# A change to a kernel

A Trainium2 kernel in raw Bass. Each change is traced through the code before it is run; then its result is given, and at the end why.

## The inputs

From the reference program:

~~~python
D_MODEL = 1024
BATCH = 1
SEQ = 256
DEPTH = 1
CHUNK = 64
ATT_HEADS = 8
HEAD_DIM = 64
ATT_WIDTH = ATT_HEADS * HEAD_DIM
LRU_WIDTH = D_MODEL - ATT_WIDTH
LRU_BLOCKS = 8
LRU_BLOCK_DIM = LRU_WIDTH // LRU_BLOCKS
CONV_WIDTH = 4
LRU_C = 8.0
Q_BLOCK = 128
N_GROUPS = 4
EXPERTS_PER_GROUP = 8
TOP_K_INNER = 2
D_EXPERT = 256
RMS_EPS = 1e-6
IN_SIZES = (ATT_WIDTH, ATT_WIDTH, ATT_WIDTH, ATT_HEADS, LRU_WIDTH, LRU_WIDTH)
IN_COLS = sum(IN_SIZES)
DEPTH_2 = 4
N_MIXERS = 3
D_FF = 2816
NORM_EPS = 1e-6
HALF_STEP = 0.5
ML_HEADS = 4
ML_DQK = D_MODEL // 8
ML_DV = D_MODEL // 4
ML_CHUNK = 64
ML_CONV = 4
ML_GATE_CAP = 15.0
ML_IN = 2 * ML_HEADS * ML_DQK + 2 * ML_HEADS * ML_DV + 2 * ML_HEADS
RW_HEAD = 64
RW_HEADS = D_MODEL // RW_HEAD
RW_LORA_W = 64
RW_LORA_A = 64
RW_LORA_G = 128
RW_LN_EPS = 64e-5
RT_HEADS = 4
RT_DK = D_MODEL // RT_HEADS
RT_DV = 2 * RT_DK
RT_CHUNK = 128
RT_ROPE_BASE = 10000.0
RT_IN = 2 * RT_HEADS * RT_DK + 2 * RT_HEADS * RT_DV
F32 = jnp.float32
def setup_inputs(seed=0):
    out = dict(first_inputs(seed))
    for name, value in second_inputs(seed + 1).items():
        if name != "x":
            out[name + "_2"] = value
    return out
def setup_inputs(seed=0):
    import zlib
    import numpy as np
    out = dict(_drawn_inputs(seed))
    spreads = {}
    factors = {'b_a': 8.0, 'b_x': 4.278, 'b_group': 2.821}
    for name, (base, spread) in spreads.items():
        noise = np.random.default_rng([zlib.crc32(name.encode()), seed]).standard_normal(out[name].shape)
        drawn = base * np.exp(spread * noise) if base else spread * noise
        out[name] = jnp.asarray(drawn.astype(out[name].dtype))
    for name, factor in factors.items():
        out[name] = (out[name] * factor).astype(out[name].dtype)
    return out
~~~

## The kernel

This version passes the check below. Parts that the changes do not touch are left out, as marked.

~~~python
from contextlib import ExitStack
import concourse.bass as bass
import numpy as np
from concourse import mybir
F32, F32R, I32 = mybir.dt.float32, mybir.dt.float32r, mybir.dt.int32
ACT, ALU = mybir.ActivationFunctionType, mybir.AluOpType
AX = mybir.AxisListType.X
P, T, D = 128, 256, 1024
KT, TT = D // P, T // P
RING, BANKS = 3, 4
PW = 256
EPS = 1e-6
# ... lines 13 to 22 left out
RW_HEADS, RW_N, RW_CHUNK = 16, 64, 64
# ... lines 24 to 74 left out
class Counts:
# ... lines 76 to 86 left out
        self.sums = 0
# ... lines 88 to 98 left out
    def crossed(self):
# ... lines 100 to 121 left out
def block_kernel(nc, d, out, consts, decays):
    ctx = ExitStack()
    with ctx:
        def sem(name):
            return ctx.enter_context(nc.semaphore(name))
# ... lines 127 to 179 left out
        bank_all, acc_all = (ctx.enter_context(nc.psum_tensor(f"{x}_all", [P, BANKS * 512], F32)) for x in ("bank", "acc"))
        bank, acc = ([x[:, i * 512:i * 512 + 512] for i in range(BANKS)] for x in (bank_all, acc_all))
# ... lines 182 to 198 left out
        turned = sem("turned")
# ... lines 200 to 226 left out
        def C(name, rows=P):
# ... lines 228 to 232 left out
        ident = C("ident")
# ... lines 234 to 242 left out
        def row_view(slot, rows=P, tiles=2):
# ... lines 244 to 293 left out
        def pe_wide_tok(pe, banks, slot, half):
            for t in range(TT):
                for k in range(KT // 2):
                    w, tok, x = slice(k * 2 * PW, k * 2 * PW + 2 * PW), slice(t * P, t * P + P), half * KT // 2 + k
# ... lines 298 to 303 left out
        def pe_narrow(pe, n, a, cols, tok, wait=None):
# ... lines 305 to 315 left out
        def pe_rows(pe, slot, k0, start, hi=mix_hi, lo=mix_lo):
            for k in range(2):
                for t in range(TT):
                    for half in range(2):
                        w, tok = slice(k * D + half * 512, k * D + half * 512 + 512), slice(t * P, t * P + P)
# ... lines 321 to 323 left out
        def pe_last_rows(pe, panels, ready, between=None):
            for t in range(TT):
                tok = slice(t * P, t * P + P)
# ... lines 327 to 347 left out
        def pe_project(pe, c, panels, columns, first=0, **more):
# ... lines 349 to 357 left out
        def act_high(act, c, t, scale, dst=act_hi):
            for j in range(KT // 2):
                act.wait_ge(turned, 8 * c.norms + 4 * t + j + 1)
# ... lines 361 to 368 left out
        def act_cross(act, c, g=None, dst=act_hi, low=True, late=True, home=None, deferred=False):
# ... lines 370 to 384 left out
            def spread(t):
                act.wait_ge(x_rstd, 2 * c.x_stats + t + 1)
                act.activation(diag[:, t, :], ident, ACT.Copy, scale=rstd[:, 2 + t:3 + t]).then_inc(diag_ready, 1)
# ... lines 388 to 436 left out
        def act_load(act, c, g):
            def spread(t):
                act.wait_ge(x_rstd, t + 1)
                act.activation(diag[:, t, :], ident, ACT.Copy, scale=rstd[:, 2 + t:3 + t]).then_inc(diag_ready, 1)
            def high(t):
                for j in range(KT // 2):
                    act.wait_ge(turned, 4 * t + max(j + 1, 4 * t * (j // 2)))
# ... lines 444 to 464 left out
        def dve_lower(dve, c, t, scale):
            for j in range(KT // 2):
                dve.wait_ge(norm_hi, 8 * c.norms + 4 * t + j + 1)
                for m in range(2):
                    k, tok = 2 * j + m, slice(t * P, t * P + P)
# ... lines 470 to 554 left out
        def dve_load(dve, c, g):
            def lower(t):
                for j in range(KT // 2):
                    dve.wait_ge(norm_hi, 4 * t + max(j + 1, 4 * t * (j // 2)))
                    for k in (2 * j, 2 * j + 1):
                        tok = slice(t * P, t * P + P)
# ... lines 561 to 616 left out
        def pe_turn(pe, c, t, low=True, quarter=None, n=None):
# ... lines 618 to 620 left out
            for k in range(KT):
# ... lines 622 to 634 left out
                if k % 2:
                    last.then_inc(turned, 1)
# ... lines 637 to 647 left out
            def wait(k):
                if k % 2 == 0:
                    pe.wait_ge(normed, 8 * (c.lows - 1) + 4 * t + k // 2 + 1)
            return wait
        def pe_half(pe, b, weights, t, wait=None, between=None):
            for k in range(KT):
# ... lines 654 to 657 left out
                w, tok = slice(k * PW, k * PW + PW), slice(t * P, t * P + P)
# ... lines 659 to 661 left out
        def pe_half_part(pe, b, weights, t, low):
            for k in range(KT):
                dst, w, tok = bank[b][:, t * PW:t * PW + PW], slice(k * PW, k * PW + PW), slice(t * P, t * P + P)
# ... lines 665 to 689 left out
        def pe_load(pe, c):
            p, n = c.p, c.n
            first, second = ((w_hi[:, q % RING, :], w_lo[:, q % RING, :]) for q in (p, p + 1))
            for t in range(TT):
                pe.wait_ge(diag_ready, t + 1)
                for k in range(KT):
                    last = pe.matmul(turn_place(c, t, k), X[:, t, k * P:k * P + P], diag[:, t, :], start=True, stop=True)
                    if k % 2:
                        last.then_inc(turned, 1)
# ... lines 699 to 943 left out
        for name, (first, rows) in VEC.items():
# ... lines 945 to 982 left out
        def pe_setup(pe):
# ... lines 984 to 990 left out
            pe.matmul(acc[3][:, 0:MIX_ROWS], rows_in[0:MIX_ROWS, 0, :], ident[0:MIX_ROWS, 0:MIX_ROWS], start=True,
# ... lines 992 to 997 left out
            def done(self, ins, key, rep=0):
                assert self.count == rep * self.size + self.at[key], (key, self.count)
                self.count += 1
                ins.then_inc(self.sem, 1)
            def wait(self, eng, key, rep=0):
                eng.wait_ge(self.sem, rep * self.size + self.at[key] + 1)
# ... lines 1004 to 1019 left out
        A_EV += [("turn", h) for h in range(4)] + [("scores", h) for h in range(4, 8)] + [("values", 0), ("values", 1)]
        A_EV += [("turn", 4), ("turn", 5), ("out", 0), ("values", 2), ("turn", 6), ("turn", 7), ("out", 1), ("values", 3)]
# ... lines 1022 to 1059 left out
        def pool_att(pool, c):
# ... lines 1061 to 1070 left out
            for odd, key in enumerate(("even", "odd")):
                rows = slice(0, ATT_HEADS) if odd else slice(64, 64 + ATT_HEADS)
                pick = ident[rows, (0 if odd else 64) + odd:(0 if odd else 64) + ATT_HEADS:2]
# ... lines 1074 to 1088 left out
        def pe_att(pe, c):
# ... lines 1090 to 1092 left out
            for j in range(VEC_TILES):
                last = pe.transpose(acc[0][:, j * P:j * P + P], rows_in[:, j, :], ident)
# ... lines 1095 to 1098 left out
            def done(last):
                last.then_inc(tensor_done, 1)
# ... lines 1101 to 1105 left out
            def scores(h):
# ... lines 1107 to 1113 left out
                for t, cols, at in ((1, T, 0), (0, P, T)):
                    pe.matmul(acc[h % 4][:, at:at + cols], qz[:, h, t * P:t * P + P], kz[:, h, 0:cols], start=True, stop=False)
                    last = pe.matmul(acc[h % 4][:, at + cols - P:at + cols], ident, C("neg_qk"), start=False, stop=True)
                done(last)
            def turn(h):
                b = result("turn", h)
                att_dve.wait(pe, ("probs", h))
                for j3, src in enumerate((T, 0, P)):
                    last = pe.transpose(b[:, j3 * P:j3 * P + P], probs[:, h % 4, src:src + P], ident)
                done(last)
            def values(pair):
                b = result("values", pair)
                for h2 in range(2):
                    head = 2 * pair + h2
                    wait_evacuated(pe, N["turn", head])
                    dst = b[64 * h2:64 * h2 + 64, :]
                    v = slice(64 * head, 64 * head + 64)
                    pe.matmul(dst[:, 0:T], v_tok[:, 0, v], probs_T[:, head % 4, 0:T], start=True, stop=False)
                    last = pe.matmul(dst[:, P:T], v_tok[:, 1, v], probs_T[:, head % 4, T:384], start=False, stop=True)
                done(last)
# ... lines 1134 to 1169 left out
            values(0)
            values(1)
# ... lines 1172 to 1174 left out
            values(2)
# ... lines 1176 to 1178 left out
            values(3)
            def ready(i):
                pe.wait_ge(lo_made, c.p + 13 + i)
                for pair in (2 * i, 2 * i + 1):
                    wait_evacuated(pe, N["values", pair])
            pe_last_rows(pe, [((c.p + 12 + i) % RING, mix_hi, mix_lo, 2 * i) for i in range(2)], ready)
            att_moved(c)
        def act_att(act, c):
# ... lines 1187 to 1229 left out
            def turned_copy(h):
                if h >= 4:
                    act.wait_ge(tensor_done, E["values", (h - 4) // 2])
                read(copy(probs_T[:, h % 4, :], got("turn", h)[:, 0:384]), "turn", h)
            def high(pair):
                att_act.done(copy(mix_hi[:, pair, :], got("values", pair)[:, 0:T]), ("high", pair))
# ... lines 1236 to 1297 left out
        def dve_att(dve, c):
# ... lines 1299 to 1338 left out
            def low(pair):
                att_act.wait(dve, ("high", pair))
                read(dve.tensor_tensor(mix_lo[:, pair, :], bank[N["values", pair] % BANKS][:, 0:T],
                                       mix_hi[:, pair, :].bitcast(F32), ALU.subtract), "values", pair)
# ... lines 1343 to 1442 left out
        HALF = P // 2
# ... lines 1444 to 1504 left out
        def pe_moe(pe, c):
            N, E = moe_places(c)
            parts, outs = moe_banks(c)
# ... lines 1508 to 1520 left out
            c.crossed()
# ... lines 1522 to 1525 left out
            def part(*key):
                return parts[MOE_USE[key] % 2]
# ... lines 1528 to 1534 left out
            def gather(r, half, b):
                cols = HALF if r == 3 else P
                pe.wait_ge(take_made, SPARSE.index(r) + 1)
# ... lines 1538 to 1555 left out
            for i, ranks in enumerate(((0, 1), (2,))):
                b = result("back", i)
                for j, r in enumerate(ranks):
                    for t in range(TT):
                        last = pe.transpose(b[:, j * T + t * P:j * T + t * P + P], moe_slot[:, r, t, :], ident)
                last.then_inc(tensor_done, 1)
            pe.wait_ge(router, 3)
            for j in range(4):
                b = result("share", j)
                for h in range(2):
                    e = 2 * j + h
                    for t in range(TT):
                        last = pe.matmul(b[:, h * T + t * P:h * T + t * P + P], combine[:, t, e:e + 1].to_broadcast([P, P]),
                                         ident, start=True, stop=True)
# ... lines 1570 to 1601 left out
            def turn(i):
                rows = HALF if EXEC[i][0] == 3 else P
                pe.wait_ge(product_ready, MOE_NTH[i])
                for m in range(2):
                    last = pe.transpose(part("G", i)[:, m * rows:m * rows + rows], gated[0:rows, i % 2, m * P:m * P + P],
                                        ident[0:rows, 0:rows])
# ... lines 1608 to 1611 left out
            def half_rows(i, half):
                r, e = EXEC[i]
                slot = MOE_PAN["D", i] % RING
                if half == 0:
                    rows_ready(i)
                    if e == 0:
                        s = SPARSE.index(r)
# ... lines 1619 to 1640 left out
            def scatter(s):
                r, last_one = SPARSE[s], s == 2
                for t in range(TT):
                    for half in range(2):
                        if t == 0:
                            pe.wait_ge(out_lo, 2 * s + half + 1)
                        to, cols = moe_back[:, r - 1, t * P:t * P + P], slice(half * 512, half * 512 + 512)
                        pe.matmul(acc[2 * t + half][:, :], to, moe_xhi[:, r - 1, cols], start=False, stop=False)
                        last = pe.matmul(acc[2 * t + half][:, :], to, moe_xlo[:, r - 1, cols], start=False, stop=last_one)
# ... lines 1650 to 1672 left out
        def act_moe(act, c):
# ... lines 1674 to 1676 left out
            parts, outs = moe_banks(c)
# ... lines 1678 to 1690 left out
            def part(*key):
                return parts[MOE_USE[key] % 2]
# ... lines 1693 to 1733 left out
            for i, (r, e) in enumerate(EXEC):
# ... lines 1735 to 1740 left out
                if i > 2:
                    ahead("D", i - 3)
                    if i - 3 in LAST_OF.values():
# ... lines 1744 to 1761 left out
        def dve_moe(dve, c):
# ... lines 1763 to 1766 left out
            parts, outs = moe_banks(c)
# ... lines 1768 to 1772 left out
            def first_of_max(dst, values, top_, width, rev, r):
                own(dve.tensor_tensor(dst, values, over(top_, TT, width), ALU.is_ge))
# ... lines 1775 to 1792 left out
            def part(*key):
                return parts[MOE_USE[key] % 2]
            def gather(r, half, b):
# ... lines 1796 to 1798 left out
                for j in range(4):
                    k = 4 * half + j
                    x = slice(k * P, k * P + cols)
                    to = moe_xhi[:, r - 1, k * P + HALF:k * P + P] if r == 3 else moe_xlo[:, r - 1, x]
                    last = dve.scalar_tensor_tensor(to, b[:, j * cols:j * cols + cols], vecs[:, g + k:g + k + 1],
# ... lines 1804 to 1904 left out
            def hidden_lo(i):
# ... lines 1906 to 1913 left out
                to = mix_hi[:, x, HALF:P] if r == 3 else mix_lo[:, x, 0:P]
                dve.tensor_tensor(to, part("G", i)[:, 0:2 * rows].rearrange("p (a b) -> p a b", a=2),
# ... lines 1916 to 1918 left out
            def outputs(i):
                r = EXEC[i][0]
                for half in range(2):
                    cols = slice(half * 512, half * 512 + 512)
                    dve.wait_ge(out_hi, 2 * SPARSE.index(r) + half + 1)
                    dve.tensor_tensor(moe_xlo[:, r - 1, cols], outs[half][:, :], moe_xhi[:, r - 1, cols].bitcast(F32),
                                      ALU.subtract).then_inc(out_lo, 1)
            for i in range(EXPERTS):
# ... lines 1927 to 1929 left out
                if i > 2:
                    ahead("D", i - 3)
                    if i - 3 in LAST_OF.values():
# ... lines 1933 to 1953 left out
        def final_crossed(c):
            c.crossed()
# ... lines 1956 to 2012 left out
        def dve_final(dve, c):
# ... lines 2014 to 2024 left out
            def scaled(t):
                dve.wait_ge(x_rstd, 2 * c.x_stats + t + 1)
                dve.wait_ge(x_summed_act, 2 * c.x_stats + t + 1)
                dve.wait_ge(turned, 8 * c.norms + 4 * t + 4)
# ... lines 2029 to 2129 left out
        def pe_ml(pe, c, r):
# ... lines 2131 to 2135 left out
            def done(last):
                last.then_inc(tensor_done, 1)
# ... lines 2138 to 2146 left out
            def decays(h):
                b = acc[h]
                for at, cols in ((0, T), (T, P)):
                    pe.matmul(b[:, at:at + cols], ident[:, h:h + 1].to_broadcast([P, P]), ml_nM[:, T - cols:T],
                              start=True, stop=False)
                    last = pe.matmul(b[:, at:at + P], ident, C("neg_st"), start=False, stop=True)
# ... lines 2153 to 2168 left out
            for t in range(TT):
                last = pe.matmul(b[0:4, t * P:t * P + P], ml_g[:, t, :], ident, start=True, stop=True)
# ... lines 2171 to 2174 left out
            for t in range(TT):
                last = pe.matmul(b[:, 4 * t:4 * t + 4], ml_nM[:, t * P:t * P + P], ident[:, 0:4], start=True, stop=True)
# ... lines 2177 to 2215 left out
            for j in range(4):
# ... lines 2217 to 2221 left out
                for m in range(2):
                    for t in range(TT):
                        k = 2 * j + m
                        last = pe.transpose(b[:, m * T + t * P:m * T + t * P + P], scratch[:, t, k * P:k * P + P], ident)
# ... lines 2226 to 2449 left out
        rt_dve = Steps("rt_dve", ["angle", "swapped"] + [f"rot{j}" for j in range(8)] + [f"S{h}" for h in range(4)]
# ... lines 2451 to 2483 left out
        def pe_rt(pe, c):
# ... lines 2485 to 2489 left out
            def done(last):
                last.then_inc(tensor_done, 1)
# ... lines 2492 to 2518 left out
            def turn(h):
                rt_dve.wait(pe, f"scaled{h}")
                for i in range(2):
                    b = result("turn", h, i)
                    for m in range(2):
                        for t in range(TT):
                            at = h % 2 * RT_DV + (2 * i + m) * P
                            last = pe.transpose(b[:, m * T + t * P:m * T + t * P + P], scratch[:, t, at:at + P], ident)
# ... lines 2527 to 2626 left out
        def dve_rt(dve, c):
# ... lines 2628 to 2650 left out
            def swapped():
                rt_act.wait(dve, "sin")
                own(dve.tensor_copy(rt_sc[:, 0, :], rt_cs[:, 1, :]))
                rt_dve.done(dve.tensor_copy(rt_sc[:, 1, :], rt_cs[:, 0, :]), "swapped")
                rt_dve.wait(dve, "swapped")
# ... lines 2656 to 2704 left out
            swapped()
# ... lines 2706 to 2750 left out
        L, CHUNKS = RW_CHUNK, T // RW_CHUNK
        (rw_s0,) = layout("rw_low", ("s0", [P, 8, T]), at=scratch_at)
        (rw_g,) = layout("rw_gate", ("g", [P, 8, T]), at=scratch_at + 8192)
        rw_hxr, rw_k, rw_v, rw_a, rw_w, rw_tmp, rw_end, rw_norm, rw_mean, rw_var, rw_ka = layout(
            "rw", ("hxr", [P, 3, 8, T]), ("k", [P, 8, T]), ("v", [P, 8, T]),
            ("a", [P, 8, T]), ("w", [P, 8, T]), ("tmp", [P, 2, 512]), ("end", [P, 8, CHUNKS]), ("norm", [P, TT, 16]),
            ("mean", [P, CHUNKS, 8]), ("var", [P, CHUNKS, 8]), ("ka", [P, 8]))
        rw_lora_hi = nc.alloc_sbuf_tensor_at("rw_lora_hi", [P, 3, T], F32R, offset=work0 + 7 * 8192)
        rw_lora_lo = nc.alloc_sbuf_tensor_at("rw_lora_lo", [P, 3, T], F32R, offset=gain_at)
        rw_h, rw_xx, rw_r = (rw_hxr[:, j, :, :] for j in range(3))
        rw_lora = rw_w[:, 0:3, :]
        rw_bonus, rw_ak, rw_rb, rw_rk = layout("rwm", ("bonus", [P, 8, T]), ("ak", [P, CHUNKS, 512]),
                                               ("rb", [P, 8, T]), ("rk", [P, 8, T]), at=act_at)
        (rw_S,) = layout("rws", ("S", [P, 2, 512]), at=gain_at)
        chunked = lambda a: a[:, :, :].rearrange("p (c x) t -> p c (x t)", c=CHUNKS)
# ... lines 2766 to 2778 left out
        RW_EV += [(x, ch) for ch in range(CHUNKS) for x in ("A", "V2", "K", "B2", "K2")]
        for l in range(1, 6):
            RW_EV += [(x, ch, l) for x in "ZU" for ch in range(CHUNKS)]
        for ch in range(CHUNKS):
# ... lines 2783 to 2787 left out
        RW_RES = {k: j for j, k in enumerate(k for k in RW_EV if k[0] not in ("A", "K", "rhs", "S", "Z"))}
        rw_L = [rw_tmp[:, 0, :], rw_tmp[:, 1, :], rw_S[:, 0, :], rw_S[:, 1, :]]
        RW_PAIR = {"A": slice(0, 2 * 512), "K": slice(2 * 512, 4 * 512)}
        def rw_pair(x, i):
            return acc_all[:, RW_PAIR[x]].rearrange("p (k i s) -> p k i s", i=2, s=RW_N)[:, :, i, :]
        RW_PARTS = {ch: [(ch,)] if ch < 3 else [(3, 0), (3, 1)] for ch in range(CHUNKS)}
        RW_DVE = ["xx"] + [("kprime", j) for j in range(4)] + ["kk", "b+", "a-", "prod", "tilde", "bonus"] + [(x, ch) for ch in range(CHUNKS) for x in ("A", "K", "Y0")]
        for l in range(1, 5):
            RW_DVE += [("Y", ch, l) for ch in range(CHUNKS)]
        for ch in range(CHUNKS):
            RW_DVE += [("low", ch - 3)] * (ch >= 3)
            RW_DVE += [("centre", ch - 1), ("var", ch - 1)] * (ch >= 1)
            RW_DVE += [("out", 1), ("low", 1), ("scale", 2)] if ch == 3 else [("S", ch, 0), ("S", ch, 1)]
            RW_DVE += [("scale", ch - 1)] * (1 <= ch < 3) + [("out", 0)] * (ch == 2)
        RW_DVE += [("centre", 3, 0), ("centre", 3, 1), ("var", 3, 0), ("var", 3, 1), ("out", 2)]
        RW_DVE += [("scale", 3, 0), ("scale", 3, 1), ("low", 2), ("out", 3, 0), ("low", 3, 0), ("out", 3, 1), ("low", 3, 1)]
        rw_dve = Steps("rw_dve", RW_DVE)
        RW_ACT = [("m", j) for j in range(4)] + ["e+", "end", "e-", "fill"] + [("Z", ch, l) for l in range(1, 6) for ch in range(CHUNKS)]
        for ch in range(CHUNKS):
            RW_ACT += [("rhs", ch, 0), ("rhs", ch, 1)] + [("square", ch - 1)] * (ch >= 1) + [("high", ch - 2)] * (ch >= 2)
        RW_ACT += [("square", 3, 0), ("square", 3, 1), ("high", 2), ("high", 3, 0), ("high", 3, 1)]
        rw_act = Steps("rw_act", RW_ACT)
        rw_pool = Steps("rw_pool", ["ka", "norm", "bonus"] + [("rstd", *p) for ch in range(CHUNKS) for p in RW_PARTS[ch]])
        def rw_places(c):
            return {k: c.n + j for k, j in RW_RES.items()}, {k: c.e + j for k, j in RW_DONE.items()}
        def rw_moved(c):
            c.p += 14; c.n += len(RW_RES); c.e += len(RW_EV)
        def rw_set(x):
            return (mix_hi, mix_lo) if RW_MIXES.index(x) % 2 else (act_hi, act_lo)
        def rw_mix(x):
            return rw_a if x in "ka" else rw_s0
        def rw_cols(part):
            return (0, 8) if len(part) == 1 else (4 * part[1], 4 * part[1] + 4)
        def sp_rw(sp, c):
            w = d["rw_w_rkv_2"][0].rearrange("i (k p) c -> i p k c", p=P)
            def project(x, i):
                for j in range(4):
                    p = c.p + RW_PAN[x] + j
                    sp_panel(sp, p, p % RING, [(col_view(p % RING), w[i, :, :, j * PW:j * PW + PW])])
            project("k", 1)
            p = c.p + RW_PAN["l1"]
            v = col_view(p % RING)
            sp.wait_ge(lo_made, p - (RING - 1))
            sp.dma_start(v[:, :, 64:128], d["rw_a1_2"][0].rearrange("(k p) c -> p k c", p=P)).then_inc(rw_extra, 16)
# ... lines 2832 to 2845 left out
        def pe_rw(pe, c):
            pe_cross(pe, c, low=False)
            N, E = rw_places(c)
            def B(*key):
                pe_result_free(pe, N[key])
                return bank[N[key] % BANKS]
            def done(last):
                last.then_inc(tensor_done, 1)
            def mix_ready(x):
                i = RW_MIXES.index(x)
                def wait(k):
                    if k % 2 == 0:
                        pe.wait_ge(rw_mlow, 4 * i + k // 2 + 1)
                return wait
            def project(x, panels=range(4)):
                hi, lo = rw_set(x)
                for j in panels:
                    p = c.p + RW_PAN[x] + j
                    pe.wait_ge(lo_made, p + 1)
                    B(x, j)
# ... lines 2866 to 2869 left out
            for x in "wag":
                b = B("l1", x)
# ... lines 2872 to 2879 left out
            b = B("sum")
# ... lines 2881 to 2889 left out
            for i, x in enumerate("wag"):
                pe.wait_ge(rw_lora_low, i + 1)
                for j in range(4):
                    b = B("l2", x, j)
# ... lines 2894 to 2899 left out
            rw_pool.wait(pe, "norm")
            for j in range(4):
                b = B("norm", j)
                for m in range(2):
                    for t in range(TT):
                        k = 2 * j + m
                        for par in range(2):
                            last = pe.matmul(b[64 * par:64 * par + 64, m * T + t * P:m * T + t * P + P],
                                             rw_norm[:, t, 2 * k + par:2 * k + par + 1].to_broadcast([P, RW_N]), ident,
                                             start=True, stop=True)
                done(last)
            project("r", range(1, 4))
            project("v")
            rw_dve.wait(pe, "prod")
            for j in range(4):
                b = B("bonus", j)
                done(pe.matmul(b[:, :], C("head_ones"), rw_s0[:, 2 * j:2 * j + 2, :].rearrange("p a t -> p (a t)"),
                               start=True, stop=True))
            def each(k0=0, k1=8):
# ... lines 2919 to 2939 stand in the diff
                    if l == 1:
                        rw_dve.wait(pe, ("A", 3) if ch < 2 else ("K", 3))
                    rw_dve.wait(pe, ("Y", ch, l - 1) if l > 1 else ("Y0", ch))
                    for k, rows in each():
                        last = pe.matmul(acc[ch][rows, k * L:k * L + L], rw_L[ch][rows, k * L:k * L + L], rw_xx[rows, k, tok],
                                         start=True, stop=True)
                    done(last)
                for ch in range(CHUNKS):
                    b = B("U", ch, l)
                    rw_act.wait(pe, ("Z", ch, l))
                    for k, rows in each():
# ... lines 2951 to 2960 stand in the diff
                return lambda rows, k: a[rows, ch, k * L:k * L + L]
            def chunk_of(a, ch):
                return lambda rows, k: a[rows, k, ch * L:ch * L + L]
            def small(a):
                return lambda rows, k: a[rows, k * L:k * L + L]
            def state(ch):
                return lambda rows, k: rw_S[rows, ch % 2, k * L:k * L + L]
            def turn(*part):
                b = B("turn", *part)
                rw_dve.wait(pe, ("scale", *part))
                k0, k1 = rw_cols(part)
                for k, rows in each(k0, k1):
                    last = pe.matmul(b[rows, k * L:k * L + L], rw_Y[rows, part[0], k * L:k * L + L], ident[rows, rows],
                                     start=True, stop=True)
                done(last)
# ... lines 2976 to 2988 stand in the diff
                    rw_act.wait(pe, ("rhs", ch, half))
                    for k, rows in each(4 * half, 4 * half + 4):
                        last = pe.matmul(b[rows, k % 4 * L:k % 4 * L + L], rw_inv[rows, ch, k * L:k * L + L],
                                         rw_rhs[rows, k * L:k * L + L], start=True, stop=True)
                    done(last)
                if ch >= 2:
# ... lines 2995 to 3001 stand in the diff
                        done(parts(half, acc[2 + half], chunk_of(rw_a, ch), small(rw_u), False, True))
                for half in range(2):
                    last = parts(half, y[half], chunk_of(rw_rb, ch), small(rw_u), False, ch == 0)
                    if ch:
                        last = parts(half, y[half], chunk_of(rw_r, ch), state(ch), False, True)
                    done(last)
# ... lines 3008 to 3014 stand in the diff
                rw_dve.wait(pe, ("low", 3, j // 2) if t else ("low", 1))
                for half in halves:
                    for k in range(2):
                        w = slice(k * D + half * 512, k * D + half * 512 + 512)
                        w_high, w_low = (w_hi[:, p % RING, w], w_lo[:, p % RING, w]) if j < 3 else (a[:, w] for a in home_of(RW_HOME))
                        last = split_product(pe, acc[2 * t + half][:, :], mix_hi[:, 2 * j + k, tok], mix_lo[:, 2 * j + k, tok],
                                             w_high, w_low, j == t and k == 0, j == 3 and k == 1)
                    if j == 3:
                        last.then_inc(tensor_done if t == half == 1 else acc_done, 1)
                return last
            rw_act.wait(pe, ("rhs", 3, 1))
            out_rows(0, 0)
            turn(2)
            out_rows(1, 0)
            turn(3, 0)
            turn(3, 1)
            out_rows(2, 0)
            done(out_rows(1, 1))
            done(out_rows(0, 1))
# ... lines 3034 to 3041 left out
        def act_rw(act, c):
# ... lines 3043 to 3051 left out
            def high(x, quarters=range(4)):
                i = RW_MIXES.index(x)
# ... lines 3054 to 3072 left out
            def k_copies(j):
                b = got("k", j)
                act.activation(rw_k[:, 2 * j:2 * j + 2, :], b[:, :].rearrange("p (m t) -> p m t", m=2), ACT.Copy)
                for m in range(2):
                    k = 2 * j + m
                    act.activation(rw_v[:, k, :], b[:, m * T:m * T + T], ACT.Copy, scale=V("k_k", k))
# ... lines 3079 to 3087 left out
            def blend(j):
                if j >= 2:
                    rw_dve.wait(act, ("kprime", j - 2))
# ... lines 3091 to 3093 left out
                for m in range(2):
                    k = 2 * j + m
                    last = act.activation(rw_tmp[:, j % 2, m * T:m * T + T], rw_a[:, k, :], ACT.Identity, scale=V("k_a", k),
# ... lines 3097 to 3124 left out
            second("a", rw_a, "a0")
# ... lines 3126 to 3137 left out
            rw_dve.wait(act, "xx")
# ... lines 3139 to 3141 left out
            rw_act.done(act.activation(rw_end[:, :, :], rw_w[:, :, L - 1::L], ACT.Exp, scale=-KAPPA), "end")
# ... lines 3143 to 3148 left out
            rw_dve.wait(act, "kk")
            for j in range(4):
                b = got("v", j)
                read(act.activation(rw_v[:, 2 * j:2 * j + 2, :], b[:, :].rearrange("p (m t) -> p m t", m=2), ACT.Copy),
                     "v", j)
                ahead(13 + j, E["v", j])
            rw_dve.wait(act, "tilde")
            diagonal = C("ident2").unsqueeze(1).to_broadcast([P, 8 * CHUNKS, L])
            rw_act.done(act.activation(rw_inv[:, :, :].rearrange("p c (k s) -> p (c k) s", s=L), diagonal, ACT.Copy), "fill")
            rw_dve.wait(act, "bonus")
            for ch in range(CHUNKS):
                for x, dst in (("V2", rw_v), ("B2", rw_a), ("K2", rw_k)):
                    b = got(x, ch)
                    read(act.activation(dst[:, :, ch * L:ch * L + L], b[:, :].rearrange("p (k s) -> p k s", s=L), ACT.Copy),
                         x, ch)
            for l in range(1, 6):
                for ch in range(CHUNKS):
                    act.wait_ge(tensor_done, E["Z", ch, l])
                    rw_act.done(act.activation(rw_Z[:, ch, :], acc[ch][:, :], ACT.Copy), ("Z", ch, l))
            def square(*part):
                k0, k1 = rw_cols(part)
                cols = slice(k0 * L, k1 * L)
                rw_dve.wait(act, ("centre", *part))
                rw_act.done(act.activation(rw_Z[:, part[0], cols], rw_Y[:, part[0], cols], ACT.Square), ("square", *part))
            def high_out(*part):
                k0, k1 = rw_cols(part)
                rw_dve.wait(act, ("out", *part))
                rw_act.done(act.activation(mix_hi[:, k0:k1, part[0] * L:part[0] * L + L],
                                           rw_Y[:, part[0], k0 * L:k1 * L].rearrange("p (k s) -> p k s", s=L), ACT.Copy),
                            ("high", *part))
            for ch in range(CHUNKS):
# ... lines 3180 to 3207 left out
        def dve_rw(dve, c):
# ... lines 3209 to 3216 left out
            def mixed(x, k, tok):
                return dve.scalar_tensor_tensor(rw_mix(x)[:, k, tok], rw_xx[:, k, tok], V("mu", 8 * RW_MU[x] + k),
                                                rw_h[:, k, tok], ALU.mult, ALU.add)
            def mix(x):
                i, reuse = RW_MIXES.index(x), {"a": "k", "g": "w", "r": "g", "v": "r"}
                for q in range(4):
                    if x in reuse:
                        dve.wait_ge(rw_mlow, 4 * RW_MIXES.index(reuse[x]) + q + 1)
# ... lines 3225 to 3227 left out
            def low(x, quarters=range(4)):
                hi, lo = rw_set(x)
                for q in quarters:
                    two = slice(2 * q, 2 * q + 2)
                    dve.wait_ge(rw_mhi, 4 * RW_MIXES.index(x) + q + 1)
# ... lines 3233 to 3276 left out
            rw_dve.done(last, "xx")
# ... lines 3278 to 3281 left out
            for j in range(4):
                two = slice(2 * j, 2 * j + 2)
                rw_act.wait(dve, ("m", j))
                rw_dve.done(dve.tensor_tensor(rw_k[:, two, :], rw_k[:, two, :],
                                              rw_tmp[:, j % 2, :].rearrange("p (m t) -> p m t", m=2), ALU.mult), ("kprime", j))
            dve.wait_ge(rw_mixed, 24)
            for j in range(4):
                b = got("norm", j)
                two = slice(2 * j, 2 * j + 2)
                last = dve.tensor_tensor(rw_h[:, two, :], rw_v[:, two, :], b[:, :].rearrange("p (m t) -> p m t", m=2),
# ... lines 3292 to 3295 left out
            rw_dve.done(dve.tensor_tensor(rw_a[:, :, :], rw_a[:, :, :], rw_h[:, :, :], ALU.mult), "kk")
# ... lines 3297 to 3299 left out
            rw_dve.wait(dve, "kk")
            rw_dve.done(dve.tensor_tensor(rw_a[:, :, :], rw_a[:, :, :], rw_xx[:, :, :], ALU.mult), "b+")
            ahead(10)
            rw_act.wait(dve, "e-")
            kk, e = (a[:, :, :].rearrange("p k (c s) -> p k c s", s=L) for a in (rw_h, rw_w))
            for k in range(KT):
                dve.tensor_scalar(kk[:, k, :, 0:1], kk[:, k, :, 0:1], -1.0, None, ALU.mult)
                last = dve.scalar_tensor_tensor(kk[:, k, :, 1:L], kk[:, k, :, 1:L], -1.0, e[:, k, :, 0:L - 1],
                                                ALU.mult, ALU.mult)
            rw_dve.done(last, "a-")
            ahead(11)
            dve.wait_ge(rw_mlow, 24)
            for j in range(4):
                wait_evacuated(dve, N["r", j])
                for k in (2 * j, 2 * j + 1):
                    last = dve.scalar_tensor_tensor(rw_s0[:, k, :], rw_r[:, k, :], V("r_k", k), rw_k[:, k, :],
                                                    ALU.mult, ALU.mult)
            rw_dve.done(last, "prod")
            ahead(12)
            ahead(13)
            rw_dve.wait(dve, "prod")
            dve.tensor_tensor(rw_k[:, :, :], rw_k[:, :, :], rw_xx[:, :, :], ALU.mult)
            rw_dve.done(dve.tensor_tensor(rw_r[:, :, :], rw_r[:, :, :], rw_w[:, :, :], ALU.mult), "tilde")
            ahead(14)
            ahead(15)
            for j in range(4):
# ... lines 3326 to 3330 left out
                last = dve.tensor_tensor(rw_bonus[:, two, :], b[:, :].rearrange("p (m t) -> p m t", m=2), rw_v[:, two, :],
# ... lines 3332 to 3334 left out
            rw_dve.done(dve.nop(), "bonus")
            rw_dve.wait(dve, "tilde")
            def mask(name):
                return C(name).unsqueeze(1).to_broadcast([P, 8, L])
            def eight(a):
                return a.rearrange("p (k s) -> p k s", s=L)
            def turned_inverse(ch):
                return dve.transpose(rw_xx[:, :, ch * L:ch * L + L], eight(rw_inv[:, ch, :]))
# ... lines 3343 to 3350 left out
            for ch in range(CHUNKS):
                tok = slice(ch * L, ch * L + L)
                dve.wait_ge(tensor_done, E["A", ch])
                dve.copy_predicated(eight(rw_inv[:, ch, :]), mask("level0").bitcast(I32), rw_pair("A", 0))
                dve.tensor_tensor(eight(rw_L[ch]), rw_pair("A", 0), mask("strict"), ALU.mult)
                rw_dve.done(dve.tensor_tensor(rw_rb[:, :, tok], rw_pair("A", 1), mask("incl"), ALU.mult), ("A", ch))
                dve.wait_ge(tensor_done, E["K", ch])
                dve.tensor_tensor(eight(rw_ak[:, ch, :]), rw_pair("K", 0), mask("strict"), ALU.mult)
                rw_dve.done(dve.tensor_tensor(rw_rk[:, :, tok], rw_pair("K", 1), mask("incl"), ALU.mult), ("K", ch))
                rw_dve.wait(dve, ("A", ch))
                rw_dve.done(turned_inverse(ch), ("Y0", ch))
            for l in range(1, 6):
                for ch in range(CHUNKS):
                    b = got("U", ch, l)
                    read(dve.copy_predicated(eight(rw_inv[:, ch, :]), mask(f"level{l}").bitcast(I32), eight(b[:, :])), "U", ch, l)
                    if l < 5:
                        wait_evacuated(dve, N["U", ch, l])
                        rw_dve.done(turned_inverse(ch), ("Y", ch, l))
# ... lines 3369 to 3372 left out
            def centre(*part):
                k0, k1 = rw_cols(part)
                ch = part[0]
                y = eight(rw_Y[:, ch, k0 * L:k1 * L])
# ... lines 3377 to 3381 left out
                rw_dve.done(dve.scalar_tensor_tensor(y, spread(mean, k1 - k0), -1.0 / RW_N, y, ALU.mult, ALU.add),
                            ("centre", *part))
            def var(*part):
                k0, k1 = rw_cols(part)
                rw_act.wait(dve, ("square", *part))
                rw_dve.done(dve.tensor_reduce(rw_var[:, part[0], k0:k1], eight(rw_Z[:, part[0], k0 * L:k1 * L]), AX, ALU.add),
                            ("var", *part))
            def scale(*part):
                k0, k1 = rw_cols(part)
                y = eight(rw_Y[:, part[0], k0 * L:k1 * L])
                rw_pool.wait(dve, ("rstd", *part))
                rw_dve.done(dve.tensor_tensor(y, y, spread(rw_var[:, part[0], k0:k1], k1 - k0), ALU.mult), ("scale", *part))
            def out(*part):
                k0, k1 = rw_cols(part)
                ch = part[0]
                tok = slice(ch * L, ch * L + L)
                y = eight(rw_Y[:, ch, k0 * L:k1 * L])
                b = got("turn", *part)
                rw_pool.wait(dve, "bonus")
                read(dve.tensor_tensor(y, eight(b[:, k0 * L:k1 * L]), rw_g[:, k0:k1, tok], ALU.mult), "turn", *part)
                wait_evacuated(dve, N[("turn", *part)])
                rw_dve.done(dve.tensor_tensor(y, y, rw_bonus[:, k0:k1, tok], ALU.add), ("out", *part))
            def low_out(*part):
                k0, k1 = rw_cols(part)
                rw_act.wait(dve, ("high", *part))
                rw_dve.done(dve.tensor_tensor(mix_lo[:, k0:k1, part[0] * L:part[0] * L + L], eight(rw_Y[:, part[0], k0 * L:k1 * L]),
                                              mix_hi[:, k0:k1, part[0] * L:part[0] * L + L].bitcast(F32), ALU.subtract), ("low", *part))
            def state(ch, half):
# ... lines 3410 to 3418 left out
                rw_dve.done(last, ("S", ch, half))
            for ch in range(CHUNKS):
# ... lines 3421 to 3454 left out
        def pool_rw(pool, c):
# ... lines 3456 to 3464 left out
            rw_dve.wait(pool, "bonus")
# ... lines 3466 to 3475 left out
            for ch in range(CHUNKS):
                for part in RW_PARTS[ch]:
                    k0, k1 = rw_cols(part)
                    v = rw_var[:, ch, k0:k1]
                    rw_dve.wait(pool, ("var", *part))
# ... lines 3481 to 3493 left out
        at = 0
# ... lines 3495 to 3575 left out
~~~

## The check

Each version is built for the chip and then run in the instruction-level simulator with its race detector on. The run must end, and the outputs must be finite and agree with the reference within bounds. A version can fail by a data race, a semaphore race, a deadlock, NaN or inf, wrong values, a read of memory that it has not written, or a refusal by the build. The simulator fills memory that was never written with NaN and refuses most reads of bytes that still belong to an earlier tile.

## Change 1, to the kernel above

~~~diff
--- before.py
+++ after.py
@@ -2919,21 +2919,25 @@
                 for k in range(k0, k1):
                     for par in range(2):
                         yield k, slice(64 * par, 64 * par + 64)
+            def swapped(rows):
+                return slice(64 - rows.start, 128 - rows.start)
             rw_dve.wait(pe, "tilde")
             for ch in range(CHUNKS):
                 tok = slice(ch * L, ch * L + L)
-                for x, left in (("A", rw_a), ("V2", rw_v), ("K", rw_k), ("B2", rw_a), ("K2", rw_k)):
-                    if x in RW_PAIR:
-                        if ch:
-                            rw_dve.wait(pe, (x, ch - 1))
-                        for k, rows in each():
-                            out = acc_all[rows, RW_PAIR[x]].rearrange("p (k i s) -> p k i s", i=2, s=L)
-                            last = pe.matmul(out[:, k, :, :], left[rows, k, tok], rw_hxr[rows, 0:3:2, k, tok], start=True, stop=True)
-                    else:
-                        b = B(x, ch)
-                        for k, rows in each():
-                            last = pe.matmul(b[rows, k * L:k * L + L], left[rows, k, tok], ident[rows, rows], start=True, stop=True)
-                    done(last)
+                for x, left, y, turned in (("A", rw_a, "V2", rw_v), ("K", rw_k, "B2", rw_a), (None, None, "K2", rw_k)):
+                    if x and ch:
+                        rw_dve.wait(pe, (x, ch - 1))
+                    b = B(y, ch)
+                    for k, rows in each():
+                        if x:
+                            to = rows if x == "A" else swapped(rows)
+                            out = acc_all[to, RW_PAIR[x]].rearrange("p (k i s) -> p k i s", i=2, s=L)
+                            last_x = pe.matmul(out[:, k, :, :], left[rows, k, tok], rw_hxr[rows, 0:3:2, k, tok], start=True, stop=True)
+                        to = rows if y == "B2" else swapped(rows)
+                        last_y = pe.matmul(b[to, k * L:k * L + L], turned[rows, k, tok], ident[rows, rows], start=True, stop=True)
+                    if x:
+                        done(last_x)
+                    done(last_y)
             for l in range(1, 6):
                 for ch in range(CHUNKS):
                     tok = slice(ch * L, ch * L + L)
@@ -2951,10 +2955,10 @@
                         at = (rows, ch, slice(k * L, k * L + L))
                         last = pe.matmul(b[rows, k * L:k * L + L], rw_Z[at], rw_inv[at], start=True, stop=True)
                     done(last)
-            def parts(half, b, left, right, start, stop):
+            def parts(half, b, left, right, start, stop, crossed=False):
                 for k, rows in each(4 * half, 4 * half + 4):
-                    at = slice(k % 4 * L, k % 4 * L + L)
-                    last = pe.matmul(b[rows, at], left(rows, k), right(rows, k), start=start and k == 4 * half,
+                    at, of = slice(k % 4 * L, k % 4 * L + L), swapped(rows) if crossed else rows
+                    last = pe.matmul(b[rows, at], left(of, k), right(of, k), start=start and k == 4 * half,
                                      stop=stop and k == 4 * half + 3)
                 return last
             def local(a, ch):
@@ -2976,13 +2980,13 @@
             for ch in range(CHUNKS):
                 for half in range(2):
                     if ch == 0:
-                        done(parts(half, acc[half], local(rw_ak, 0), chunk_of(rw_v, 0), True, True))
+                        done(parts(half, acc[half], local(rw_ak, 0), chunk_of(rw_v, 0), True, True, True))
                     else:
                         rw_dve.wait(pe, ("S", ch - 1, half))
                         done(parts(half, acc[half], chunk_of(rw_h, ch), state(ch), False, True))
                 if ch < 3:
                     for half in range(2):
-                        parts(half, acc[2 + half], chunk_of(rw_k, ch), chunk_of(rw_v, ch), True, False)
+                        parts(half, acc[2 + half], chunk_of(rw_k, ch), chunk_of(rw_v, ch), True, False, True)
                 for half in range(2):
                     b = B("u", ch, half)
                     wait_evacuated(pe, N["U", ch, 5])
@@ -2995,7 +2999,7 @@
                     turn(ch - 2)
                 y = [B("y", ch, half) for half in range(2)]
                 for half in range(2):
-                    parts(half, y[half], chunk_of(rw_rk, ch), chunk_of(rw_v, ch), True, False)
+                    parts(half, y[half], chunk_of(rw_rk, ch), chunk_of(rw_v, ch), True, False, True)
                 for half in range(2):
                     wait_evacuated(pe, N["u", ch, half])
                     if ch < 3:
@@ -3008,7 +3012,7 @@
                 if ch < 3:
                     for half in range(2):
                         rw_act.wait(pe, ("rhs", ch, half))
-                        parts(half, acc[half], local(rw_ak, ch + 1), chunk_of(rw_v, ch + 1), True, False)
+                        parts(half, acc[half], local(rw_ak, ch + 1), chunk_of(rw_v, ch + 1), True, False, True)
             def out_rows(j, t, halves=(0, 1)):
                 p, tok = c.p + RW_PAN["out"] + j, slice(t * P, t * P + P)
                 pe.wait_ge(lo_made, p + 1)
~~~

### Trace

1. The diff in order.
 - Hunk 1 adds `swapped(rows)` and regroups the five per-chunk products into pairs (A,V2), (K,B2) and K2 alone. V2, K and K2 now land in the other partition half. It touches `acc_all`, the `bank` ring, `tensor_done`, and the local names `turned` and `y`.
 - Hunk 2 gives `parts` a `crossed` flag, which reads both operands from the other half while the output stays at `rows`.
 - Hunk 3 sets `crossed` for `rw_ak`·`rw_v` at chunk 0 (acc[0], acc[1]) and `rw_k`·`rw_v` (acc[2], acc[3]).
 - Hunk 4 sets it for `rw_rk`·`rw_v` into the y banks.
 - Hunk 5 sets it for `rw_ak`·`rw_v` of chunk ch+1 into acc[0], acc[1].

2. Numbers of the swap. `swapped(slice(0,64))` is 64:128 and `swapped(slice(64,128))` is 0:64. Each left operand keeps K=64 and each output has 64 partitions. For K the output is acc_all[64:128] when the operands are on 0:64. The rearranged `out[:, k, :, :]` has 2·64 columns, k=0..7 fill 1024 columns over two banks, and each k covers 128 columns, so no matmul crosses a bank. Shapes stay legal.

3. Does every consumer see matching halves? ACT copies V2 into `rw_v`, K2 into `rw_k` and B2 into `rw_a` on the same partitions, so `rw_v` and `rw_k` become swapped and `rw_a` stays straight. DVE turns K into `rw_ak` and `rw_rk`, swapped, and A into `rw_inv` and `rw_rb`, straight. The products ak·v, k·v and rk·v pair swapped with swapped and write at `rows`, which is the right head. The products b·u, rb·u, h·state and r·state use straight data. All four crossed calls cover all uses of swapped tensors in the shown lines. The masks already served one head per half; a per-head mask has the same 64 rows in each. Values agree.

4. Is an old reader of straight `rw_v` or `rw_k` hit? The bonus product reads `rw_v`, and ACT starts its V2 copies after `rw_dve.wait(act, "bonus")`. "prod" and "tilde" also precede the copies. This closes.

5. Are counts in order? `RW_EV` lists A, V2, K, B2, K2 per chunk. The new code increments on `last_x` and then `last_y`, giving A, V2, K, B2, then K2. At k=7, par=1, `last_x` is issued before `last_y`, and the Trainium skill's tensor-engine page states that MATMULs complete in program order. Hence `E["A", ch]` and `E["V2", ch]` keep their meaning. Reads of `rw_a` by A precede B2's increment, and reads of `rw_k` by K precede K2's, so ACT's overwrites stay ordered.

6. Can the earlier `B(y, ch)` deadlock? In `RW_RES` the ring positions from V2,0 are 0, B2,0 at 1, K2,0 at 2, V2,1 at 3. V2,1 needs the entry four earlier, before V2,0; B2,1 needs V2,0 evacuated; V2,2 (6) needs K2,0 (2). The evacuations of V2,0 and K2,0 by ACT wait only on "bonus" and products already issued. DVE's K,ch-1 wait needs only earlier products. No cycle appears, including at ch=3.

7. Do the new names shadow anything? `turned` becomes local to `pe_rw`; the outer semaphore of that name is used inside other functions through their own closure. No printed line of `pe_rw` reads the semaphore. Some `pe_rw` lines are left out, so nothing more is claimed. `y` is reassigned before its later use.

8. Which array tiles write which bank? Before, every 64×64 product of `pe_rw` read partitions r and wrote partitions r: tiles (0,0) and (64,64). Among these products, in any bank, quadrants 0-1 came from row tile 0 and quadrants 2-3 from row tile 64. In hunk 1, A writes with (0,0),(64,64) in `acc` while V2 uses (0,64),(64,0) in a `bank` bank. Those are different banks, and reuse of each bank waits for evacuation. This part closes.

9. Do accumulations mix row tiles? Take y[0] at ch=3, output rows 0:64. `parts(half, y[half], chunk_of(rw_rk, ch), ..., True, False, True)` reads 64:128, row tile 64. Then `parts(half, y[half], chunk_of(rw_rb, ch), small(rw_u), False, ch == 0)` reads 0:64, row tile 0, into the same 64-column slots of the same bank and quadrants 0-1. The PSUM page of the Trainium skill says that TensorE writes from different row tiles of one tiling mode into one bank × quadrant must be synchronized by software, or they collide. Issue order is not offered there as that synchronization.

10. Is a wait between them enough? The line between is `wait_evacuated(pe, N["u", ch, half])`. The u product was issued before the crossed y products, and its evacuation depends only on that product. So the wait may already be met while the crossed y writes are in flight. At ch=3 only y[1]'s eight crossed matmuls stand between y[0]'s crossed and straight ones; no increment is attached to the crossed ones. At ch<3 sixteen b·u matmuls intervene, again with no wait on the crossed writes.

11. acc[2+half]: crossed k·v precedes the u product, and u's evacuation implies that u, and by matmul completion order the earlier crossed ones, finished. This place closes. For acc[half], hunk 5's crossed ak·v precedes straight h·state after `rw_dve.wait(pe, ("S", ch - 1, half))`. S is built from acc[2+half], whose last increment came before the crossed ones, so it does not cover them. A second exposed place, from ch=1 on.

12. Weighing: values, counts, lifetimes and slots hold. What remains is unordered writes from row tiles 64 and 0 to the same PSUM addresses, first met with y at chunk 0, and again in acc[0] and acc[1]. Queue order with in-order completion may make this benign in a lenient detector, which leaves real doubt. The forecast is a PSUM conflict between TensorE writes, reported as a data race.

Verdict before the run: it fails with a data race (chance of passing: 36 in 100).

### Result

The version failed with a data race.

~~~text
PsumBankConflict: PSUM bank conflict (core 0): PE WRITE(bank_all) and the earlier PE WRITE(bank_all) both use PSUM bank 1, partitions 0-31, and nothing orders them: the earlier instruction is PE instruction #8782 and engine PE is only synchronized with PE instructions through #8775. PSUM collision: two Tensor Engine matmuls from different row tiles (stationary operands at SBUF partitions 64 and 0, tiling mode 64x64) write the same PSUM bank quadrant (partitions 0-63 and 0-63) without ordering. The PE array runs different row tiles of one tiling mode concurrently; on trn2 this is NRT error 1004 (PSUM_COLLISION) at 4 or more fp32 columns per matmul and silently wrong sums at 1-2 columns.
Prior Instruction I-17517 :  PE Matmult out=[dt.float32@bank_all_set+704:[[2048, 64], [1, 64]]] in=[dt.float32@rw_v_157_set+131840:[[2048, 64], [1, 64]], dt.float32@rwm_rk_171_set+131840:[[2048, 64], [1, 64]]] start_tensor_calc=False stop_tensor_calc=False tile_size=(64, 64) tile_position=(64, 0) 
Current Instruction I-17545 :  PE Matmult out=[dt.float32@bank_all_set+512:[[2048, 64], [1, 64]]] in=[dt.float32@rw_tmp_160_set+512:[[1024, 64], [1, 64]], dt.float32@rwm_rb_170_set:[[2048, 64], [1, 64]]] start_tensor_calc=False stop_tensor_calc=False tile_size=(64, 64) tile_position=(0, 0) 
~~~

## Trying a fix

Steps 9 and 10, at chunk 0: #8782 is the crossed `rw_rk` product's k=3 in y[0]; #8775 ends the u products, and the current `rw_rb` matmul is unordered. Both y and step 11's acc[half] need a wait on their crossed products.

~~~diff
--- before.py
+++ after.py
@@ -2809,4 +2809,5 @@
         rw_act = Steps("rw_act", RW_ACT)
         rw_pool = Steps("rw_pool", ["ka", "norm", "bonus"] + [("rstd", *p) for ch in range(CHUNKS) for p in RW_PARTS[ch]])
+        rw_cross = Steps("rw_cross", [(x, ch, half) for ch in range(CHUNKS) for x in ("y", "ak") for half in range(2)][:-2])
         def rw_places(c):
             return {k: c.n + j for k, j in RW_RES.items()}, {k: c.e + j for k, j in RW_DONE.items()}
@@ -2984,4 +2985,5 @@
                     else:
                         rw_dve.wait(pe, ("S", ch - 1, half))
+                        rw_cross.wait(pe, ("ak", ch - 1, half))
                         done(parts(half, acc[half], chunk_of(rw_h, ch), state(ch), False, True))
                 if ch < 3:
@@ -3000,5 +3002,5 @@
                 y = [B("y", ch, half) for half in range(2)]
                 for half in range(2):
-                    parts(half, y[half], chunk_of(rw_rk, ch), chunk_of(rw_v, ch), True, False, True)
+                    rw_cross.done(parts(half, y[half], chunk_of(rw_rk, ch), chunk_of(rw_v, ch), True, False, True), ("y", ch, half))
                 for half in range(2):
                     wait_evacuated(pe, N["u", ch, half])
@@ -3006,4 +3008,5 @@
                         done(parts(half, acc[2 + half], chunk_of(rw_a, ch), small(rw_u), False, True))
                 for half in range(2):
+                    rw_cross.wait(pe, ("y", ch, half))
                     last = parts(half, y[half], chunk_of(rw_rb, ch), small(rw_u), False, ch == 0)
                     if ch:
@@ -3013,5 +3016,6 @@
                     for half in range(2):
                         rw_act.wait(pe, ("rhs", ch, half))
-                        parts(half, acc[half], local(rw_ak, ch + 1), chunk_of(rw_v, ch + 1), True, False, True)
+                        rw_cross.done(parts(half, acc[half], local(rw_ak, ch + 1), chunk_of(rw_v, ch + 1), True, False, True),
+                                      ("ak", ch, half))
             def out_rows(j, t, halves=(0, 1)):
                 p, tok = c.p + RW_PAN["out"] + j, slice(t * P, t * P + P)
~~~

Each straight product now waits for the last crossed matmul of its own half, already issued, so no deadlock arises. Fourteen increments follow the key order, and `tensor_done` keeps its counts. The acc[2 + half] banks are already ordered by the u evacuation. The new risks are one more semaphore and the left-out constructor of `Steps`; wrong values hidden by the first fault are also possible. These look small. Chance of passing: 88 in 100.

The patched version passed the check.

The run confirms that with both waits the version passes, in the simulator and not on a chip. The patch cures the fault and keeps the whole swap. "Each straight product now waits" is false: `rw_a`·`rw_u` into acc[2 + half] gets no wait. No run tested the acc[half] wait alone. The printed code shows no other place to mend.

## Why change 1 failed

The deciding rule is in the message and on the PSUM page of the Trainium skill: TensorE writes from different row tiles of one tiling mode into one bank × quadrant need synchronization. Before the change the products that accumulate into one quadrant of these banks came from one row tile, so no wait was needed between them. A chip can be harmed where the two writes overlap in time: the page measured error 1004 at 4 or more fp32 columns, and each matmul here has 64.

The trace in hindsight. Steps 9 and 10 decided it, and the result settles step 12's doubt about a "lenient detector". Steps 10 and 11 rest partly on left-out lines: the body of `wait_evacuated` and the DVE `state` function that builds S. Step 7 admits its own gap. Step 11's second place, acc[half], is guarded in the patched version by a wait for `("ak", ch - 1, half)`; no message named it and it was not run alone. The k·v place that step 11 closed got no wait, and the patched version passed.

To carry over. When a change moves the operands or the outputs of matmuls that use only part of the array's rows, list the row tiles of every matmul that writes each PSUM bank × quadrant. Between two different row tiles of one tiling mode, look for a semaphore wait or an explicit drain that covers the last matmul of the first group. A wait on that matmul or on the completion of a later one covers it; a wait on an earlier product does not.
